# A change to a kernel

A Trainium2 kernel in Tile. Each change is traced through the code before it is run; then its result is given, and at the end why.

## The inputs

From the reference program:

~~~python
D_MODEL = 1024
BATCH = 1
SEQ = 1024
DEPTH = 2
DEC_BATCH = 8
DEC_SEQ = 16
PAST_LEN = 512
CHUNK = 64
A_WIDTH = 256
A_GROUPS = 4
A_GDIM = A_WIDTH // A_GROUPS
A_CHUNK = 128
B_HEADS = 4
B_DK = 64
B_DV = 64
B_KWIDTH = B_HEADS * B_DK
B_WIDTH = B_HEADS * B_DV
C_HEADS = 8
C_KV_HEADS = 2
C_REP = C_HEADS // C_KV_HEADS
C_HEAD_DIM = 64
C_WIDTH = C_HEADS * C_HEAD_DIM
C_KV_WIDTH = C_KV_HEADS * C_HEAD_DIM
WINDOW = 128
WIN_CHUNKS = WINDOW // CHUNK
CACHE_ROWS = min(WINDOW, PAST_LEN)
ROPE_DIM = C_HEAD_DIM // 4
ROPE_THETA = 500000.0
MIX_WIDTH = A_WIDTH + B_WIDTH + C_WIDTH
IN_SIZES = (A_WIDTH, A_WIDTH, A_WIDTH, B_KWIDTH, B_KWIDTH, B_WIDTH, B_WIDTH, C_WIDTH, C_KV_WIDTH, C_KV_WIDTH, C_WIDTH)
IN_WIDTH = sum(IN_SIZES)
DEEPNORM_ALPHA = (2 * DEPTH) ** 0.25
DEEPNORM_BETA = (8 * DEPTH) ** -0.25
LN_EPS = 1e-5
RMS_EPS = 1e-6
kernel_name = "hybrid_stream_gmlp_hgrn2_swa_step"
_drawn_inputs = setup_inputs
def setup_inputs(seed: int = 0) -> dict:
    key = jax.random.key(seed)
    ks = jax.random.split(key, 16)
    nrm = jax.random.normal
    f32 = jnp.float32
    return {
        "x_prompt": nrm(ks[0], (BATCH, SEQ, D_MODEL), f32),
        "x_sample": nrm(ks[1], (DEC_BATCH, DEC_SEQ, D_MODEL), f32),
        "cache_k": nrm(ks[2], (DEPTH, DEC_BATCH, CACHE_ROWS, C_KV_HEADS, C_HEAD_DIM), f32),
        "cache_v": nrm(ks[3], (DEPTH, DEC_BATCH, CACHE_ROWS, C_KV_HEADS, C_HEAD_DIM), f32),
        "state_hgrn": 0.5 * nrm(ks[4], (DEPTH, DEC_BATCH, B_HEADS, B_DK, B_DV), f32),
        "w_in": nrm(ks[5], (DEPTH, D_MODEL, IN_WIDTH), f32) * D_MODEL ** -0.5,
        "ln_v_g": 1.0 + 0.02 * nrm(ks[6], (DEPTH, A_WIDTH), f32),
        "ln_v_b": 0.02 * nrm(ks[7], (DEPTH, A_WIDTH), f32),
        "w_s": nrm(ks[8], (DEPTH, A_GROUPS, A_CHUNK, A_CHUNK), f32) * A_CHUNK ** -0.5,
        "b_s": 1.0 + 0.02 * nrm(ks[9], (DEPTH, A_GROUPS, A_CHUNK), f32),
        "lb_param": 0.1 * nrm(ks[10], (DEPTH, B_KWIDTH), f32),
        "norm_b_g": 1.0 + 0.02 * nrm(ks[11], (DEPTH, B_DV), f32),
        "sinks": 0.5 * nrm(ks[12], (DEPTH, C_HEADS), f32),
        "w_out": nrm(ks[13], (DEPTH, MIX_WIDTH, D_MODEL), f32) * (MIX_WIDTH ** -0.5) * DEEPNORM_BETA,
        "ln_g": 1.0 + 0.02 * nrm(ks[14], (DEPTH, D_MODEL), f32),
        "ln_b": 0.02 * nrm(ks[15], (DEPTH, D_MODEL), f32),
    }
def setup_inputs(seed=0):
    import zlib
    import numpy as np
    out = dict(_drawn_inputs(seed))
    spreads = {}
    factors = {'cache_k': 2.711,
     'state_hgrn': 2.893,
     'ln_v_g': 7.674,
     'ln_v_b': 7.883,
     'b_s': 27.216,
     'norm_b_g': 23.945,
     'sinks': 64.0}
    for name, (base, spread) in spreads.items():
        noise = np.random.default_rng([zlib.crc32(name.encode()), seed]).standard_normal(out[name].shape)
        drawn = base * np.exp(spread * noise) if base else spread * noise
        out[name] = __import__('jax').numpy.asarray(drawn.astype(out[name].dtype))
    for name, factor in factors.items():
        out[name] = (out[name] * factor).astype(out[name].dtype)
    return out
~~~

## The kernel

This version passes the check below.

~~~python
import numpy as np
from contextlib import ExitStack
import concourse.bass as bass
import concourse.tile as tile
from concourse import mybir
from concourse._compat import with_exitstack
F32 = mybir.dt.float32
F32R = mybir.dt.float32r
BF16 = mybir.dt.bfloat16
U32 = mybir.dt.uint32
AF = mybir.ActivationFunctionType
ALU = mybir.AluOpType
AX = mybir.AxisListType
PSUM = bass.MemoryType.PSUM
DRAM = bass.MemoryType.DRAM
DEPTH = 2
D = 1024
P = 128
CB = 256
ALPHA = float((2 * DEPTH) ** 0.25)
LN_EPS = 1e-5
RMS_EPS = 1e-6
TINY = float(2.0 ** -60)
NWST = 2
WDVE = (3,)
NB1 = 3
NC4 = 3
GROUPS = ((0, 1, 2), (3, 4, "s"), (5, 6, 7))
SG = 1
LEVELS = (32, 16, 8, 4)
_O = {}
_off = 0
for _n, _w in (("idn", 128), ("bo", 128), ("mAp", 128), ("mAs", 128), ("m4", 128), ("cos", 144), ("sin", 144),
               ("bo2", 2), ("par", 2), ("mh", 8), ("rmp", 128), ("rms", 128)):
    _O[_n] = (_off, _w)
    _off += _w
NCONST = _off
def _constants():
    c = np.zeros((128, NCONST), np.float32)
    def put(n, a):
        o, w = _O[n]
        c[:, o:o + w] = a
    j = np.arange(128)[:, None]
    i = np.arange(128)[None, :]
    put("idn", np.eye(128))
    put("bo", (j // 64 == i // 64))
    put("mAp", (j // 64 == i // 64) & (i // 8 > j // 8))
    put("mAs", (j // 16 == i // 16) & (i // 8 > j // 8))
    put("m4", (j // 8 == i // 8) & (i // 4 > j // 4))
    inv = np.power(500000.0, -np.arange(0, 16, 2) / 16.0).astype(np.float32)
    pos = np.concatenate([512 + np.tile(np.arange(16), 8), np.arange(1024)]).astype(np.float32)
    ang = (pos[:, None] * inv[None, :]).astype(np.float32).astype(np.float64)
    cos, sin = np.cos(ang), np.sin(ang)
    lay = lambda a: a.reshape(9, 128, 16).transpose(1, 0, 2).reshape(128, 144)
    put("cos", lay(np.concatenate([cos, cos], 1)))
    put("sin", lay(np.concatenate([-sin, sin], 1)))
    put("bo2", (j // 64 == np.arange(2)[None]) / 256.0)
    put("par", (j // 16 % 2 == np.arange(2)[None]))
    put("mh", -0.5)
    t = np.arange(128)
    put("rmp", (t % 64 != 0)[None])
    put("rms", (t % 16 != 0)[None])
    return c
@with_exitstack
def body(ctx: ExitStack, tc: tile.TileContext, A, O, cst):
    nc = tc.nc
    act, dve, pool, pe = nc.scalar, nc.vector, nc.gpsimd, nc.tensor
    kp = ctx.enter_context(tc.tile_pool(name="kp", bufs=1))
    sp = ctx.enter_context(tc.tile_pool(name="sp", bufs=1))
    ps_mm = ctx.enter_context(tc.tile_pool(name="ps_mm", bufs=2, space=PSUM))
    ps_ax = ctx.enter_context(tc.tile_pool(name="ps_ax", bufs=6, space=PSUM))
    dp = ctx.enter_context(tc.tile_pool(name="dp", bufs=1, space=DRAM))
    uid = [0]
    def T(tag, shape, bufs, dt=F32):
        uid[0] += 1
        return sp.tile(shape, dt, tag=tag, bufs=bufs, name=f"{tag}_{uid[0]}")
    def K(name, shape, dt=F32):
        return kp.tile(shape, dt, tag=name, name=name)
    def MM(shape):
        uid[0] += 1
        return ps_mm.tile(shape, F32, tag="mm", name=f"mm_{uid[0]}")
    def AXT(shape):
        uid[0] += 1
        return ps_ax.tile(shape, F32, tag="ax", name=f"ax_{uid[0]}")
    def copy(o, i):
        return act.activation(o, i, AF.Copy)
    rings = {}
    def acquire(tag, bufs, *writers):
        r = rings.setdefault(tag, [0, []])
        r[0] += 1
        k = r[0] - 1 - bufs
        if k >= 0:
            for w in writers:
                tc.add_manual_dep(w.ins, r[1][k].ins.name, mybir.DependencyInfo(
                    mybir.DependencyClass.NoSync, mybir.DependencyReason.SCHED_ONLY), reason="ring order")
    def release(tag, ins, n=1):
        rings[tag][1] += [ins] * n
    def tt(e, o, a, b, op):
        return e.tensor_tensor(o, a, b, op=op)
    def split(hi, lo, src, lo_eng):
        w = copy(hi, src)
        tt(lo_eng, lo, src, hi.bitcast(F32), ALU.subtract)
        return w
    ct = K("ct", [P, NCONST])
    nc.sync.dma_start(ct[:, 0:P], cst[:, 0:P])
    def C(n):
        o, w = _O[n]
        return ct[:, o:o + w]
    idn, bo, m4 = C("idn"), C("bo"), C("m4").bitcast(U32)
    bo2, par, mh = C("bo2"), C("par"), C("mh")
    cosT = C("cos").rearrange("p (t c) -> p t c", c=16)
    sinT = C("sin").rearrange("p (t c) -> p t c", c=16)
    mrow = K("mrow", [1, 320], BF16)
    dve.memset(mrow[:, 0:64], 1.0)
    dve.memset(mrow[:, 64:128], 0.0)
    dve.memset(mrow[:, 128:192], 1.0)
    dve.memset(mrow[:, 192:320], -1e30)
    m_lo, m_hi, m_neg = mrow[:, 0:128], mrow[:, 64:192], mrow[:, 192:320]
    sinkP = K("sinkP", [P, DEPTH, 8])
    nsinkP = K("nsinkP", [P, DEPTH, 8])
    sinkG = K("sinkG", [64, DEPTH, 2])
    sinkS = K("sinkS", [64, DEPTH, 2, 2])
    nsinkS = K("nsinkS", [64, DEPTH, 2, 2])
    lbt = K("lbt", [P, 2, DEPTH])
    lbm, lbe = K("lbm", [P, 2]), K("lbe", [P, 2, DEPTH])
    lbd, lb, lbo = K("lbd", [P, 2]), K("lb", [P, 2]), K("lbo", [P, 2])
    def params():
        nc.sync.dma_start(ct[:, P:], cst[:, P:])
        nc.sync.dma_start(sinkP.rearrange("p l h -> p (l h)"),
                          A["sinks"].rearrange("l h -> (l h)").partition_broadcast(P))
        dve.tensor_scalar(nsinkP, sinkP, -1.0, None, ALU.mult)
        for r in range(4):
            for l in range(DEPTH):
                nc.sync.dma_start(sinkG[r * 16:(r + 1) * 16, l, :].unsqueeze(2),
                                  A["sinks"][l].rearrange("(g r) -> g r", r=4)[:, r:r + 1].partition_broadcast(16))
        for b in range(2):
            dve.tensor_copy(sinkS[:, :, b, :], sinkG)
        dve.tensor_scalar(nsinkS, sinkS, -1.0, None, ALU.mult)
        for l in range(DEPTH):
            nc.sync.dma_start(lbt[:, :, l], A["lb_param"][l].rearrange("(q p) -> p q", p=P))
        tt(dve, lbm, lbt[:, :, 0], lbt[:, :, 1], ALU.max)
        tt(dve, lbe, lbt, lbm.unsqueeze(2).to_broadcast([P, 2, DEPTH]), ALU.subtract)
        act.activation(lbe, lbe, AF.Exp)
        tt(dve, lbd, lbe[:, :, 0], lbe[:, :, 1], ALU.add)
        dve.reciprocal(lbd, lbd)
        tt(dve, lb, lbe[:, :, 1], lbd, ALU.mult)
        dve.tensor_scalar(lbo, lb, -1.0, 1.0, ALU.mult, ALU.add)
    x1 = dp.tile([9 * P, D], F32, tag="x1", name="x1")
    def xrows(l, t):
        if l > 0:
            i = 0 if t == "s" else t + 1
            return x1[i * P:(i + 1) * P, :]
        return A["x_sample"].rearrange("b t d -> (b t) d") if t == "s" else A["x_prompt"][0, t * P:(t + 1) * P, :]
    def yrows(l, t):
        if l + 1 < DEPTH:
            i = 0 if t == "s" else t + 1
            return x1[i * P:(i + 1) * P, :]
        return O["y_sample"].rearrange("b t d -> (b t) d") if t == "s" else O["y_prompt"][0, t * P:(t + 1) * P, :]
    lay = {l: {} for l in range(DEPTH)}
    def setup_out(l):
        d = lay[l]
        for n, k in (("ln_g", "lng"), ("ln_b", "lnb")):
            d[k] = T(k, [P, D], 1)
            nc.sync.dma_start(d[k], A[n][l].partition_broadcast(P))
    def setup_b(l):
        d = lay[l]
        ng = T("ng", [P, 1], 2)
        for h in range(2):
            nc.sync.dma_start(ng[h * 64:(h + 1) * 64, :], A["norm_b_g"][l].unsqueeze(1))
        dve.tensor_scalar(ng, ng, 0.25, None, ALU.mult)
        S = T("S", [P, 2, 64], 2)
        acquire("S", 1, dve.memset(S, 0.0))
        d["ng"], d["S"] = ng, S
    def setup_a(l):
        d = lay[l]
        for n, k in (("ln_v_g", "vg"), ("ln_v_b", "vb")):
            d[k] = T(k, [P, 256], 1)
            nc.sync.dma_start(d[k], A[n][l].partition_broadcast(P))
        bsP, bsS = T("bsP", [P, 4], 2), T("bsS", [P, 4], 2)
        nc.sync.dma_start(bsP, A["b_s"][l].rearrange("g i -> i g"))
        for b in range(8):
            nc.sync.dma_start(bsS[b * 16:(b + 1) * 16, :], A["b_s"][l][:, 0:16].rearrange("g i -> i g"))
        d["bsP"], d["bsS"] = bsP, bsS
        d["raw"] = []
        raw = T("kvt", [P, 4, P], 1)
        acquire("kvt", 1, nc.sync.dma_start(raw, A["w_s"][l].rearrange("g i j -> i g j")))
        yield
        wsP, wsS = T("wsP", [P, 4, P], 1), T("wsS", [P, 4, P], 1)
        d["wsP"], d["wsS"] = wsP, wsS
        ps = AXT([P, 4, P])
        for g in range(4):
            tr = pe.transpose(ps[:, g, :], raw[:, g, :], idn)
        release("kvt", tr)
        copy(wsP, ps)
        dve.memset(wsP[64:128, :, 0:64], 0.0)
        raw = T("kvt", [P, 4, P], 1)
        acquire("kvt", 1, pool.memset(raw, 0.0))
        for b in range(8):
            s = slice(b * 16, (b + 1) * 16)
            nc.sync.dma_start(raw[s, :, s], A["w_s"][l][:, 0:16, 0:16].rearrange("g i j -> i g j"))
        yield
        ps = AXT([P, 4, P])
        for g in range(4):
            tr = pe.transpose(ps[:, g, :], raw[:, g, :], idn)
        release("kvt", tr)
        copy(wsS, ps)
    order = [(l, g) for l in range(DEPTH) for g in range(3)]
    IN_COLS = (2304, 1792, 2048, 1024, 768, 1280, 1536, 256, 2560, 2816, 0, 512)
    wlist = []
    for n, (l, g) in enumerate(order):
        for b, c in enumerate(IN_COLS):
            wlist.append((A["w_in"][l], c))
            if b == 2 and n > 0:
                wlist += [(A["w_out"][order[n - 1][0]], cb * CB) for cb in range(4)]
    wlist += [(A["w_out"][order[-1][0]], cb * CB) for cb in range(4)]
    wq = []
    wpos = [0]
    def issue_w():
        if wpos[0] >= len(wlist):
            return
        src, c0 = wlist[wpos[0]]
        wpos[0] += 1
        with tc.high_priority(offset=4000):
            wh, wl = T("wh", [P, 8, CB], 2, F32R), T("wl", [P, 8, CB], 2, F32R)
            for kk in range(4):
                st = T("wst", [P, 2, CB], NWST)
                nc.sync.dma_start(st, src[kk * 256:(kk + 1) * 256, c0:c0 + CB].rearrange("(k p) n -> p k n", p=P))
                split(wh[:, 2 * kk:2 * kk + 2, :], wl[:, 2 * kk:2 * kk + 2, :], st, dve if kk in WDVE else pool)
        wq.append((wh, wl))
    def next_w():
        w = wq.pop(0)
        issue_w()
        return w
    lanes = {"C": [], "B": [], "X": []}
    def step(name):
        lane = lanes[name]
        if lane:
            try:
                next(lane[0])
            except StopIteration:
                lane.pop(0)
                step(name) if name != "X" else None
    def drain(*names):
        while any(lanes[n] for n in names):
            for n in names:
                step(n)
    def tick():
        for n in ("C", "B", "X"):
            for _ in range(rate.get(n, 1)):
                step(n)
    rate = {}
    def prod(out, lh, ll, rh, rl):
        n = 0
        for a, b in ((lh, rh), (ll, rh), (lh, rl)):
            for k in range(8):
                pe.matmul(out, a(k), b(k), start=n == 0, stop=n == 23)
                n += 1
    def tok_major(w, x, tt_, evac):
        ps = MM([P, CB])
        prod(ps, lambda k: x[0][:, k, tt_ * P:(tt_ + 1) * P], lambda k: x[1][:, k, tt_ * P:(tt_ + 1) * P],
             lambda k: w[0][:, k, :], lambda k: w[1][:, k, :])
        evac(ps)
        tick()
    def feat_major(w, x, u, evac):
        ps = MM([P, 384])
        prod(ps, lambda k: w[0][:, k, u * P:(u + 1) * P], lambda k: w[1][:, k, u * P:(u + 1) * P],
             lambda k: x[0][:, k, :], lambda k: x[1][:, k, :])
        evac(ps)
        tick()
    def silu2(ps, n, out=None):
        t = T("tanh", [P, 384], 1)[:, 0:n]
        act.activation(t, ps, AF.Tanh, scale=0.5)
        out = t if out is None else out
        dve.scalar_tensor_tensor(out, t, 1.0, ps, ALU.add, ALU.mult)
        return out
    def rstd(out, var, eps):
        dve.tensor_scalar(out, var, eps, None, ALU.add)
        pool.tensor_tensor(out, out, mh[:, :out.shape[-1]], op=ALU.pow)
    kT = K("kT", [P, 4, 2, P], F32R)
    xh, xl = K("xh", [P, 8, 384], F32R), K("xl", [P, 8, 384], F32R)
    mixh, mixl = K("mixh", [P, 8, 384], F32R), K("mixl", [P, 8, 384], F32R)
    x, mix = (xh, xl), (mixh, mixl)
    def load_x(l, tiles):
        r = []
        for t in tiles:
            xr = T("xrow", [P, D], 3)
            nc.sync.dma_start(xr, xrows(l, t))
            r.append(xr)
        return r
    def build_x(xr, tl):
        for hf in range(2):
            ps = AXT([P, 4, P])
            for k in range(4):
                pe.transpose(ps[:, k, :], xr[:, (4 * hf + k) * P:(4 * hf + k + 1) * P], idn)
            o = (slice(None), slice(4 * hf, 4 * hf + 4), slice(tl * P, (tl + 1) * P))
            split(xh[o], xl[o], ps, dve)
    def rope(l, t, qk):
        ti = 0 if t == "s" else t + 1
        a, b = T("otmp", [P, 10, 16], 1), T("rot", [P, 10, 16], 1)
        cb = cosT[:, ti:ti + 1, :].to_broadcast([P, 10, 16])
        s0 = sinT[:, ti:ti + 1, 0:8].to_broadcast([P, 10, 8])
        s1 = sinT[:, ti:ti + 1, 8:16].to_broadcast([P, 10, 8])
        tt(dve, a, qk[:, :, 0:16], cb, ALU.mult)
        tt(dve, b[:, :, 0:8], qk[:, :, 8:16], s0, ALU.mult)
        tt(dve, b[:, :, 8:16], qk[:, :, 0:8], s1, ALU.mult)
        tt(dve, qk[:, :, 0:16], a, b, ALU.add)
        if t == "s":
            nc.sync.dma_start(O["new_k_sample"][l].rearrange("b t g d -> (b t) g d"), qk[:, 8:10, :])
        elif t == 7:
            nc.sync.dma_start(O["new_k_prompt"][l, 0], qk[:, 8:10, :])
    def qk_split(qk):
        qhl = T("c4", [P, 8, 2, 64], NC4, F32R)
        acquire("c4", NC4, split(qhl[:, :, 0, :], qhl[:, :, 1, :], qk[:, 0:8, :], dve))
        kd = T("kd", [P, 2, 2, 2, 64], 1, F32R)
        acquire("kd", 1, split(kd[:, :, 0], kd[:, :, 1], qk[:, 8:10, :].unsqueeze(2).to_broadcast([P, 2, 2, 64]), dve))
        return qhl, kd
    def k_transpose(kd):
        ps = AXT([P, 4, P])
        for c in range(4):
            tr = pe.transpose(ps[:, c, :], kd[:, c // 2, c % 2].rearrange("p a d -> p (a d)").bitcast(F32), idn)
        release("kd", tr)
        return ps
    def transposes(qhl, kd, slot, smp):
        copy(kT[:, :, slot, :], k_transpose(kd))
        qT = T("qT", [P, 8, P], 1, F32R)
        for hf in range(2):
            ps = AXT([P, 4, P])
            for h in range(4):
                tr = pe.transpose(ps[:, h, :], qhl[:, 4 * hf + h].rearrange("p a d -> p (a d)").bitcast(F32), idn)
            if smp:
                copy(qT.rearrange("p h t -> p (h t)").rearrange("p (b h i) -> p h b i", h=8, i=16)[:, 4 * hf:4 * hf + 4],
                     ps.rearrange("p h (b i) -> p h b i", i=16))
            else:
                copy(qT[:, 4 * hf:4 * hf + 4, :], ps)
        release("c4", tr)
        return qT
    def scores(l, t, g, qT):
        first, so = t == 0, t % 2
        sl = slice(so * P, (so + 1) * P) if first else slice(0, 256)
        m = T("sm", [P, 20], 12)
        mx, nM, rs, es, rc = (m[:, 4 * i:4 * i + 4] for i in range(5))
        pss = []
        for j in range(2):
            ps = AXT([P, 2, 256])
            pss.append(ps)
            for hh in range(2):
                for c in range(2):
                    kk = kT[:, 2 * g + c, so, :] if first else kT[:, 2 * g + c, :, :].rearrange("p s k -> p (s k)")
                    pe.matmul(ps[:, hh, sl], qT[:, 4 * g + 2 * j + hh, :], kk, start=hh + c == 0, stop=False)
            pe.matmul(ps[:, :, so * P + 64:so * P + 128], m_lo, m_neg, start=False, stop=first)
            if not first:
                pe.matmul(ps[:, :, (1 - so) * P:(1 - so) * P + 64], m_hi, m_neg, start=False, stop=True)
            dve.tensor_reduce(mx[:, 2 * j:2 * j + 2], ps[:, :, sl], AX.X, ALU.max)
        gs = slice(4 * g, 4 * g + 4)
        dve.scalar_tensor_tensor(nM, mx, -0.125, nsinkP[:, l, gs], ALU.mult, ALU.min)
        tt(dve, es, sinkP[:, l, gs], nM, ALU.add)
        pt = T("c4", [P, 4, 256], NC4)
        acquire("c4", NC4, *[act.activation(pt[:, h, sl], pss[h // 2][:, h % 2, sl], AF.Exp, bias=nM[:, h:h + 1],
                                            scale=0.125, accum_out=rs[:, h:h + 1]) for h in range(4)])
        act.activation(es, es, AF.Exp)
        tt(dve, es, es, rs, ALU.add)
        dve.reciprocal(rc, es)
        for h in range(4):
            dve.tensor_scalar(pt[:, h, sl], pt[:, h, sl], rc[:, h:h + 1], None, ALU.mult)
        return pt
    def p_transpose(pt, b, last):
        ps = AXT([P, 4, P])
        for h in range(4):
            tr = pe.transpose(ps[:, h, :], pt[:, h, b * P:(b + 1) * P], idn)
        ph, pl = T("php", [P, 4, P], 4, F32R), T("php", [P, 4, P], 4, F32R)
        acquire("php", 4, split(ph, pl, ps, dve))
        acquire("php", 4)
        if last:
            release("c4", tr)
        return ph, pl
    def attend(g, pso, vv, pp, first, last, oT):
        for n in range(2):
            mm = pe.matmul(pso.rearrange("p h t -> p (h t)"), vv[:, g].rearrange("p a d -> p (a d)"),
                           pp[n].rearrange("p h t -> p (h t)"), start=first and n == 0, stop=last and n == 1)
        release("php", mm, 2)
        if not last:
            return
        po = pso.rearrange("p (r two) t -> p r two t", two=2)
        tmp = T("otmp", [P, 2, P], 1)
        copy(tmp[0:64], po[64:128, :, 0, :])
        copy(tmp[64:128], po[0:64, :, 1, :])
        tt(dve, oT[0:64, 2 * g:2 * g + 2, :], po[0:64, :, 0, :], tmp[0:64], ALU.add)
        tt(dve, oT[64:128, 2 * g:2 * g + 2, :], po[64:128, :, 1, :], tmp[64:128], ALU.add)
    def lane_c(l, tiles, qks, vhl, vprev, vraw, oT):
        todo = [(tl, t) for tl, t in enumerate(tiles) if t != "s"]
        nt = len(todo)
        smp = nt < 3
        blocks = []
        for n, (tl, t) in enumerate(todo):
            for g in range(2):
                bs = [(1 - t % 2, vhl[tl - 1] if tl else vprev)] if t else []
                blocks.append((n, tl, t, g, bs + [(t % 2, vhl[tl])]))
        pre = qk_split(qks[todo[0][0]])
        yield
        qT = transposes(*pre, todo[0][1] % 2, False)
        yield
        pts, pps, pso = {}, {}, {}
        sgen = None
        for k in range(2 * len(blocks) + 4):
            u, ph = divmod(k, 2)
            if u >= 2 and u - 2 < len(blocks):
                n, tl, t, g, bs = blocks[u - 2]
                if ph == 0:
                    pso[u - 2] = AXT([P, 4, P])
                if ph < len(bs):
                    attend(g, pso[u - 2], bs[ph][1], pps.pop((u - 2, ph)), ph == 0, ph == len(bs) - 1,
                           oT[:, :, tl * P:(tl + 1) * P])
            if u >= 1 and u - 1 < len(blocks):
                bs = blocks[u - 1][4]
                if ph < len(bs):
                    pps[(u - 1, ph)] = p_transpose(pts[u - 1], bs[ph][0], ph == len(bs) - 1)
            if ph == 0 and u < len(blocks):
                n, tl, t, g, bs = blocks[u]
                pts[u] = scores(l, t, g, qT)
                if g == 0:
                    pre = qk_split(qks[todo[n + 1][0]]) if n + 1 < nt else (qk_split(qks[2]) if smp else None)
            if ph == 1 and u < len(blocks) and blocks[u][3] == 1:
                n = blocks[u][0]
                if n + 1 < nt:
                    qT = transposes(*pre, todo[n + 1][1] % 2, False)
                elif smp:
                    sgen = attn_sample(l, pre, oT[:, :, 2 * P:3 * P], vraw)
                    next(sgen)
            elif sgen is not None:
                next(sgen)
            yield
        if sgen is not None:
            yield from sgen
    def attn_sample(l, pre, oT, vown):
        qT = transposes(*pre, 1, True).rearrange("p h t -> p (h t)")
        ld = {}
        def load_k(bp):
            ckr = T("ckr", [P, 2, 2, 64], 1)
            nc.sync.dma_start(ckr.rearrange("p b g d -> p b (g d)"),
                              A["cache_k"][l, 2 * bp:2 * bp + 2].rearrange("b r g d -> r b (g d)"))
            return ckr
        def load_v(bp):
            cvr = T("cvr", [P, 4, 64], 1)
            nc.sync.dma_start(cvr.rearrange("p (b g) d -> p b (g d)", b=2),
                              A["cache_v"][l, 2 * bp:2 * bp + 2].rearrange("b r g d -> r b (g d)"))
            vnr = T("vnr", [16, 4, 64], 1)
            for b in range(2):
                r0 = (2 * bp + b) * 16
                nc.sync.dma_start(vnr[:, 2 * b:2 * b + 2, :].rearrange("p g d -> p (g d)"), vown[r0:r0 + 16, :])
            return cvr, vnr
        def k_split(ckr, b):
            kdc = T("kd", [P, 2, 2, 2, 64], 1, F32R)
            acquire("kd", 1, split(kdc[:, :, 0], kdc[:, :, 1], ckr[:, b].unsqueeze(2).to_broadcast([P, 2, 2, 64]), dve))
            return kdc
        ckr = load_k(0)
        yield
        psn = AXT([64, 8, 2, 16])
        for b in range(8):
            for g in range(2):
                for c in range(2):
                    pe.matmul(psn[:, b, g, :], qT[:, b * 128 + g * 64:b * 128 + g * 64 + 64],
                              kT[:, 2 * g + c, 1, b * 16:(b + 1) * 16], start=c == 0, stop=c == 1)
        sn = T("sn", [64, 16, 16], 1)
        copy(sn, psn.rearrange("p b g k -> p (b g) k"))
        mxn = T("mxn", [64, 16], 1)
        dve.tensor_reduce(mxn, sn, AX.X, ALU.max)
        kd = k_split(ckr, 0)
        yield
        kTc, pts, pcs, vs = {}, {}, {}, {}
        NB = 4
        for k in range(2 * NB + 6):
            u, ph = divmod(k, 2)
            if ph == 0 and 0 <= u - 3 < NB:
                bp = u - 3
                vc, vn, pc, pw = pcs.pop(bp)
                pso = AXT([P, 4, 64])
                for n in range(4):
                    vv = vc[:, n].rearrange("p a d -> p (a d)")
                    vw = vn[:, n].rearrange("p a d -> p (a d)")
                    for q, (a, b) in enumerate(((vv, pc[:, 0, n]), (vv, pc[:, 1, n]), (vw, pw[:, 0, n]),
                                                (vw, pw[:, 1, n]))):
                        mm = pe.matmul(pso[:, n, :], a, b, start=q == 0, stop=q == 3)
                release("php", mm, 4)
                po = pso.rearrange("p (b g) (r two t) -> p b (g r) two t", b=2, two=2, t=16)
                tmp = T("otmp", [P, 2, 4, 16], 1)
                for b in range(2):
                    bs = slice((2 * bp + b) * 16, (2 * bp + b + 1) * 16)
                    copy(tmp[0:64, b], po[64:128, b, :, 0, :])
                    copy(tmp[64:128, b], po[0:64, b, :, 1, :])
                    tt(dve, oT[0:64, :, bs], po[0:64, b, :, 0, :], tmp[0:64, b], ALU.add)
                    tt(dve, oT[64:128, :, bs], po[64:128, b, :, 1, :], tmp[64:128, b], ALU.add)
            if ph == 0 and 0 <= u - 2 < NB:
                bp = u - 2
                pt = pts.pop(bp)
                psc = AXT([P, 4, 64])
                for n in range(4):
                    pe.transpose(psc[:, n, :], pt[:, n, 0:128], idn[0:64, 0:64])
                psw = AXT([16, 4, 64])
                for n in range(4):
                    tr = pe.transpose(psw[:, n, :], pt[:, n, 128:144], idn[0:64, 0:64])
                release("c4", tr)
                cvr, vnr = vs.pop(bp)
                vc = T("php", [P, 4, 2, 64], 4, F32R)
                acquire("php", 4, split(vc[:, :, 0, :], vc[:, :, 1, :], cvr, dve))
                vn = T("php", [16, 4, 2, 64], 4, F32R)
                acquire("php", 4, split(vn[:, :, 0, :], vn[:, :, 1, :], vnr, dve))
                pc = T("php", [P, 2, 4, 64], 4, F32R)
                acquire("php", 4, split(pc[:, 0], pc[:, 1], psc, dve))
                pw = T("php", [16, 2, 4, 64], 4, F32R)
                acquire("php", 4, split(pw[:, 0], pw[:, 1], psw, dve))
                pcs[bp] = (vc, vn, pc, pw)
            if ph == 0 and 0 <= u - 1 < NB:
                bp = u - 1
                ps = AXT([64, 4, P])
                for b in range(2):
                    for g in range(2):
                        q0 = (2 * bp + b) * 128 + g * 64
                        for c in range(2):
                            mm = pe.matmul(ps[:, 2 * b + g, :], qT[:, q0:q0 + 64], kTc[bp][:, b, 2 * g + c, :],
                                           start=c == 0, stop=c == 1)
                release("c4", mm)
                m = T("sm", [64, 24], 12)
                mx, nM, rs, es, dn, rc = (m[:, 4 * i:4 * i + 4] for i in range(6))
                sk = sinkS[:, l].rearrange("p b g -> p (b g)")
                dve.tensor_reduce(mx, ps, AX.X, ALU.max)
                tt(dve, mx, mx, mxn[:, 4 * bp:4 * bp + 4], ALU.max)
                dve.scalar_tensor_tensor(nM, mx, -0.125, nsinkS[:, l].rearrange("p b g -> p (b g)"), ALU.mult, ALU.min)
                tt(dve, es, sk, nM, ALU.add)
                act.activation(es, es, AF.Exp)
                pt = T("c4", [64, 4, 144], NC4)
                nb = nM.unsqueeze(2)
                w0 = dve.scalar_tensor_tensor(pt[:, :, 0:128], ps, 0.125, nb.to_broadcast([64, 4, 128]), ALU.mult,
                                              ALU.add)
                w1 = dve.scalar_tensor_tensor(pt[:, :, 128:144], sn[:, 4 * bp:4 * bp + 4, :], 0.125,
                                              nb.to_broadcast([64, 4, 16]), ALU.mult, ALU.add)
                acquire("c4", NC4, w0, w1)
                act.activation(pt, pt, AF.Exp)
                dve.tensor_reduce(rs, pt, AX.X, ALU.add)
                tt(dve, dn, rs, es, ALU.add)
                dve.reciprocal(rc, dn)
                tt(dve, pt, pt, rc.unsqueeze(2).to_broadcast([64, 4, 144]), ALU.mult)
                pts[bp] = pt
                vs[bp] = load_v(bp)
            if u < NB:
                if ph == 0:
                    kTc[u] = T("c4", [P, 2, 4, P], NC4, F32R)
                wr = copy(kTc[u][:, ph], k_transpose(kd))
                if ph == 0:
                    acquire("c4", NC4, wr)
                    kd = k_split(ckr, 1)
                    if u + 1 < NB:
                        ckr = load_k(u + 1)
                elif u + 1 < NB:
                    kd = k_split(ckr, 0)
            yield
    def blk(a, s):
        return a.rearrange("p c (n s) -> p c n s", s=s)
    def dv(a, dl, base=0):
        o = {1: 256, 2: 448, 3: 576}[dl] - base
        return a[:, o:o + 64 * (4 - dl)].rearrange("p (c n s) -> p c n s", c=2, s=4 - dl)
    def hpre(t, tl, q2, kk, G):
        sl = slice(tl * P, (tl + 1) * P)
        smp = t == "s"
        levels = LEVELS[2:] if smp else LEVELS
        nl = len(levels)
        CH = 16 if smp else 64
        Gt, qt, kt = G[:, :, sl], q2[:, :, sl], kk[:, :, sl]
        X, F = T("X", [P, 4, 2, P], 1), T("F", [P, 640], 1)
        QG, D0 = (T(k, [P, 2, P], 1) for k in ("EG", "D0"))
        KD = F[:, 0:256].rearrange("p (c t) -> p c t", c=2)
        gl = blk(Gt, CH)[:, :, :, CH - 1:CH]
        tt(dve, F[:, 0:256].rearrange("p (c n s) -> p c n s", c=2, s=CH), gl.to_broadcast([P, 2, P // CH, CH]),
           blk(Gt, CH), ALU.subtract)
        g4, q4, k4 = blk(Gt, 4), blk(qt, 4), blk(kt, 4)
        for dl in (1, 2, 3):
            tt(dve, dv(F, dl), g4[:, :, :, dl:], g4[:, :, :, 0:4 - dl], ALU.subtract)
        act.activation(F, F, AF.Exp)
        act.activation(QG, Gt, AF.Exp)
        EG = T("egl", [P, 2, P // CH], 2)
        dve.tensor_copy(EG, blk(QG, CH)[:, :, :, CH - 1])
        xw = []
        for li, s in enumerate(levels):
            gv, xv = blk(Gt, 2 * s), blk(X[:, li], 2 * s)
            M = gv[:, :, :, s - 1:s].to_broadcast([P, 2, P // (2 * s), s])
            xw.append(tt(dve, xv[:, :, :, 0:s], M, gv[:, :, :, 0:s], ALU.subtract))
            xw.append(tt(dve, xv[:, :, :, s:], gv[:, :, :, s:], M, ALU.subtract))
        acquire("X", 1, *xw)
        act.activation(X[:, 0:nl], X[:, 0:nl], AF.Exp)
        tt(pool, KD, kt, KD, ALU.mult)
        for li, s in enumerate(levels):
            xv = blk(X[:, li], 2 * s)
            tt(pool, xv[:, :, :, 0:s], xv[:, :, :, 0:s], blk(kt, 2 * s)[:, :, :, 0:s], ALU.mult)
            tt(dve, xv[:, :, :, s:], xv[:, :, :, s:], blk(qt, 2 * s)[:, :, :, s:], ALU.mult)
        tt(pool, D0, qt, kt, ALU.mult)
        for dl in (1, 2, 3):
            tt(pool, dv(F, dl), dv(F, dl), k4[:, :, :, 0:4 - dl], ALU.mult)
            tt(dve, dv(F, dl), dv(F, dl), q4[:, :, :, dl:], ALU.mult)
        tt(pool, QG, qt, QG, ALU.mult)
        return X, F, D0, EG, QG, KD
    def lane_b(l, tiles, q2, kk, G, zb, vts):
        d = lay[l]
        hs = [(h, slice((h % 2) * 64, (h % 2) * 64 + 64), h // 2) for h in range(4)]
        pre = hpre(tiles[0], 0, q2, kk, G)
        fin = None
        yield
        for tl, t in enumerate(tiles):
            X, F, D0, EG, QG, KD = pre
            smp = t == "s"
            vt = vts[tl]
            sl = slice(tl * P, (tl + 1) * P)
            pst = AXT([P, 4, P])
            for c in range(2):
                pe.transpose(pst[:, c, :], KD[:, c, :], idn)
                pe.transpose(pst[:, 2 + c, :], vt[:, c * P:(c + 1) * P], idn)
            kvt = T("kvt", [P, 4, P], 1)
            acquire("kvt", 1, copy(kvt, pst))
            KDt, vT = kvt[:, 0:2, :].rearrange("p c t -> p (c t)"), kvt[:, 2:4, :]
            i8 = 0 if smp else 2
            psA = [AXT([P, 2, 2, P]) for _ in range(2)]
            def xx(h, li, s):
                return X[(h % 2) * 64:(h % 2) * 64 + 64, li, h // 2, s]
            for c in range(2):
                for lv in range(2):
                    for u in range(2):
                        f = xx(2 * c + u, i8 + lv, slice(0, P))
                        mm = pe.matmul(psA[u][:, c, lv, :], f, f, start=True, stop=True)
            if not smp:
                for h in range(4):
                    for a in range(4):
                        j, i = slice(32 * a, 32 * a + 16), slice(32 * a + 16, 32 * a + 32)
                        pe.matmul(psA[h % 2][j, h // 2, 0, i], xx(h, 1, j), xx(h, 1, i), start=True, stop=True)
                    for a in range(2):
                        j, i = slice(64 * a, 64 * a + 32), slice(64 * a + 32, 64 * a + 64)
                        mm = pe.matmul(psA[h % 2][j, h // 2, 0, i], xx(h, 0, j), xx(h, 0, i), start=True, stop=True)
            release("X", mm)
            AT = T("AT", [P, 4, P], 1)
            mA = C("mAs" if smp else "mAp")
            for u in range(2):
                au = AT.rearrange("p (c u) t -> p u c t", u=2)[:, u]
                tt(dve, au, psA[u][:, :, 0, :], mA.unsqueeze(1).to_broadcast([P, 2, P]), ALU.mult)
                dve.copy_predicated(au, m4.unsqueeze(1).to_broadcast([P, 2, P]), psA[u][:, :, 1, :])
            if fin is not None:
                fin()
            yield
            psd, pse = AXT([P, 2, P]), AXT([P, 384])
            pe.matmul(psd, bo, D0, start=True, stop=True)
            pe.matmul(pse, bo, F[:, 256:640], start=True, stop=True)
            dirc = T("t1b", [P, 2, P], NB1)
            v4, dd4 = blk(vT, 4), blk(dirc, 4)
            tt(dve, dirc, psd, vT, ALU.mult)
            for dl in (1, 2, 3):
                tt(dve, dv(F, dl), dv(pse, dl, 256), v4[:, :, :, 0:4 - dl], ALU.mult)
            for dl in (1, 2, 3):
                tt(pool, dd4[:, :, :, dl:4], dd4[:, :, :, dl:4], dv(F, dl), ALU.add)
            if smp:
                st = T("X", [P, 8, 2, 64], 1)
                sld = []
                for b in range(8):
                    ld = nc.sync.dma_start(st[:, b], A["state_hgrn"][l, b].rearrange("(c u) k v -> (u k) c v", u=2))
                    sld.append(ld)
                acquire("X", 1, *sld)
            yield
            pso = AXT([P, 2, P])
            for h, hp, c in hs:
                pe.matmul(pso[hp, c, :], vt[:, h * 64:(h + 1) * 64], AT[:, h, :], start=c == 0, stop=False)
            if smp:
                for b in range(8):
                    bs = slice(b * 16, (b + 1) * 16)
                    for h, hp, c in hs:
                        pe.matmul(pso[hp, c, bs], st[hp, b, c, :], QG[hp, c, bs], start=False, stop=b == 7 and c == 1)
                vm = F[:, 0:512].rearrange("p (u c) -> p u c", u=2)
                for u in range(2):
                    dve.tensor_scalar(vm[:, u, :], vt, par[:, u:u + 1], None, ALU.mult)
            else:
                psks = []
                for ch in range(2):
                    psk = AXT([P, 2, 64])
                    psks.append(psk)
                    rows = slice(64 * ch, 64 * ch + 64)
                    for h, hp, c in hs:
                        mk = pe.matmul(psk[hp, c, :], KDt[rows, h * 64:(h + 1) * 64], vt[rows, h * 64:(h + 1) * 64],
                                  start=True, stop=True)
                release("kvt", mk)
                def inter(ch):
                    cs = slice(64 * ch, 64 * ch + 64)
                    S = d["S"]
                    for h, hp, c in hs:
                        pe.matmul(pso[hp, c, cs], S[hp, c, :], QG[hp, c, cs], start=False, stop=ch == 1 and c == 1)
                    Sn = T("S", [P, 2, 64], 2)
                    for c in range(2):
                        up = dve.scalar_tensor_tensor(Sn[:, c, :], S[:, c, :], EG[:, c, ch:ch + 1],
                                                      psks[ch][:, c, :], ALU.mult, ALU.add)
                    if t == 7 and ch == 1:
                        release("S", up)
                    d["S"] = Sn
                inter(0)
            yield
            if smp:
                for q in range(4):
                    psk = AXT([P, 2, 2, 64])
                    for b2 in range(2):
                        b = 2 * q + b2
                        rows = slice(32 * q, 32 * q + 32)
                        for h, hp, c in hs:
                            mk = pe.matmul(psk[hp, b2, c, :], KDt[rows, h * 64:(h + 1) * 64],
                                           vm[rows, b2, h * 64:(h + 1) * 64], start=True, stop=True)
                    for b2 in range(2):
                        b = 2 * q + b2
                        for c in range(2):
                            up = dve.scalar_tensor_tensor(st[:, b, c, :], st[:, b, c, :], EG[:, c, b:b + 1],
                                                          psk[:, b2, c, :], ALU.mult, ALU.add)
                release("X", up)
                release("kvt", mk)
                for b in range(8):
                    nc.sync.dma_start(O["new_hgrn_sample"][l, b].rearrange("(c u) k v -> (u k) c v", u=2), st[:, b])
            else:
                inter(1)
                if t == 7:
                    nc.sync.dma_start(O["new_hgrn_prompt"][l, 0].rearrange("(c u) k v -> (u k) c v", u=2), d["S"])
            o = T("t1b", [P, 2, P], NB1)
            tt(dve, o, pso, dirc, ALU.add)
            sq = T("t1b", [P, 2, P], NB1)
            tt(dve, sq, o, o, ALU.mult)
            if tl < 2:
                pre = hpre(tiles[tl + 1], tl + 1, q2, kk, G)
            yield
            psm = AXT([P, 4])
            for c in range(2):
                pe.matmul(psm[:, 2 * c:2 * c + 2], sq[:, c, :], bo2, start=True, stop=True)
            r4 = T("sm", [P, 4], 12)
            rstd(r4, psm, RMS_EPS)
            rx = T("t1b", [P, 4, 64], NB1)
            dve.tensor_copy(rx, r4.unsqueeze(2).to_broadcast([P, 4, 64]))
            yield
            def fin(o=o, rx=rx, sl=sl):
                psr = AXT([P, 2, P])
                for c in range(2):
                    pe.transpose(psr[:, c, :], rx[:, 2 * c:2 * c + 2, :].rearrange("p h v -> p (h v)"), idn)
                tt(dve, o, psr, o, ALU.mult)
                dve.scalar_tensor_tensor(o, o, d["ng"][:, 0:1], zb[:, :, sl], ALU.mult, ALU.mult)
                split(mix[0][:, 2:4, sl], mix[1][:, 2:4, sl], o, pool)
        yield
        fin()
    def lane_a(l, g, v3, u3):
        d = lay[l]
        runs = [(0, 2, "P"), (2, 3, "S")] if g == SG else [(0, 3, "P")]
        for q in range(2):
            ps = AXT([P, 2, 3, 64])
            for a, b, m in runs:
                for e in range(2):
                    gg = 2 * q + e
                    pe.matmul(ps[:, e, a:b, :], d["ws" + m][:, gg, :], v3[:, a:b, gg * 64:(gg + 1) * 64],
                              start=True, stop=True)
            for a, b, m in runs:
                for e in range(2):
                    gg = 2 * q + e
                    cs = slice(gg * 64, (gg + 1) * 64)
                    dve.scalar_tensor_tensor(u3[:, a:b, cs], ps[:, e, a:b, :], d["bs" + m][:, gg:gg + 1], u3[:, a:b, cs],
                                             ALU.add, ALU.mult)
        yield
        yield
        for c in range(2):
            ps = AXT([P, 384])
            for tl in range(3):
                pe.transpose(ps[:, tl * P:(tl + 1) * P], u3[:, tl, c * P:(c + 1) * P], idn)
            split(mix[0][:, c, :], mix[1][:, c, :], ps, dve)
    def out_proj(l, tiles):
        d = lay[l]
        if "lng" not in d:
            setup_out(l)
        ys = load_x(l, tiles)
        sts = [T("lst", [P, 4, 6], 3) for _ in tiles]
        for cb in range(4):
            w = next_w()
            for tl, t in enumerate(tiles):
                cs = slice(cb * CB, (cb + 1) * CB)
                def ev(ps):
                    dve.scalar_tensor_tensor(ys[tl][:, cs], ys[tl][:, cs], ALPHA, ps, ALU.mult, ALU.add)
                    dve.bn_stats(sts[tl][:, cb, :], ys[tl][:, cs])
                    if cb == 3:
                        out_norm(l, t, ys[tl], sts[tl])
                tok_major(w, mix, tl, ev)
    def out_norm(l, t, y, st):
        d = lay[l]
        mv = T("sm", [P, 4], 12)
        dve.bn_aggr(mv[:, 0:2], st.rearrange("p a b -> p (a b)"))
        rstd(mv[:, 2:3], mv[:, 1:2], LN_EPS)
        dve.scalar_tensor_tensor(y, y, mv[:, 0:1], d["lng"], ALU.subtract, ALU.mult)
        dve.scalar_tensor_tensor(y, y, mv[:, 2:3], d["lnb"], ALU.mult, ALU.add)
        nc.sync.dma_start(yrows(l, t), y)
    ctx.enter_context(tc.manual_schedule(engines={mybir.EngineType.PE}))
    xrs = load_x(0, GROUPS[0])
    issue_w()
    params()
    pending = None
    vprev = None
    for tl in range(3):
        build_x(xrs[tl], tl)
    for n, (l, g) in enumerate(order):
        tiles = GROUPS[g]
        if g == 0:
            setup_b(l)
        d = lay[l]
        qks = [T("qk", [P, 10, 64], 3) for _ in tiles]
        vhl = [T("vhl", [P, 2, 2, 64], 4, F32R) if t != "s" else None for t in tiles]
        vraw = T("vraw", [P, 128], 1) if g > 0 else None
        w = next_w()
        for tl, t in enumerate(tiles):
            def ev(ps):
                dve.tensor_copy(qks[tl][:, 8:10, :], ps[:, 0:128].rearrange("p (g d) -> p g d", g=2))
                v = ps[:, 128:256].rearrange("p (g d) -> p g d", g=2)
                if t != "s":
                    split(vhl[tl][:, :, 0, :], vhl[tl][:, :, 1, :], v, dve)
                if t in ("s", 7):
                    copy(vraw, ps[:, 128:256])
                    dst = O["new_v_sample"][l].rearrange("b t g d -> (b t) (g d)") if t == "s" else \
                        O["new_v_prompt"][l, 0].rearrange("r g d -> r (g d)")
                    nc.sync.dma_start(dst, vraw)
            tok_major(w, x, tl, ev)
        for qb in range(2):
            w = next_w()
            for tl, t in enumerate(tiles):
                def ev(ps):
                    copy(qks[tl][:, 4 * qb:4 * qb + 4, :], ps.rearrange("p (h d) -> p h d", h=4))
                    if qb == 1:
                        rope(l, t, qks[tl])
                tok_major(w, x, tl, ev)
        drain("B", "X")
        oT = T("oT", [P, 4, 384], 1)
        lanes["C"].append(lane_c(l, tiles, qks, vhl, vprev, vraw, oT))
        vprev = vhl[2] if g != SG else vhl[1]
        if pending is not None:
            out_proj(*pending)
        if g == 0:
            lanes["X"].append(setup_a(l))
        fr, q2, kk, G, zb = (T("t3k", [P, 2, 384], 5) for _ in range(5))
        w = next_w()
        for u in range(2):
            feat_major(w, x, u, lambda ps: copy(fr[:, u, :], ps))
        act.activation(fr, fr, AF.Sigmoid)
        if l > 0:
            for u in range(2):
                dve.tensor_scalar(fr[:, u, :], fr[:, u, :], lbo[:, u:u + 1], lb[:, u:u + 1], ALU.mult, ALU.add)
        dve.tensor_scalar(kk, fr, -1.0, 1.0, ALU.mult, ALU.add)
        dve.tensor_scalar(fr, fr, 1.0, TINY, ALU.min, ALU.max)
        act.activation(fr, fr, AF.Ln)
        for u in range(2):
            for tl, t in enumerate(tiles):
                ts = slice(tl * P, (tl + 1) * P)
                dve.tensor_tensor_scan(G[:, u, ts], C("rms" if t == "s" else "rmp"), fr[:, u, ts], 0.0, ALU.mult, ALU.add)
        w = next_w()
        for u in range(2):
            feat_major(w, x, u, lambda ps: silu2(ps, 384, q2[:, u, :]))
        vts = [T("vt", [P, 256], 3) for _ in range(3)]
        w = next_w()
        for tl in range(3):
            tok_major(w, x, tl, lambda ps: copy(vts[tl], ps))
        lanes["B"].append(lane_b(l, tiles, q2, kk, G, zb, vts))
        w = next_w()
        for u in range(2):
            feat_major(w, x, u, lambda ps: silu2(ps, 384, zb[:, u, :]))
        v3 = T("t3k", [P, 3, 256], 5)
        w = next_w()
        mv = T("sm", [P, 3, 2], 12)
        for tl in range(3):
            def ev(ps):
                copy(v3[:, tl, :], ps)
                st = T("sm", [P, 6], 12)
                dve.bn_stats(st, v3[:, tl, :])
                dve.bn_aggr(mv[:, tl, :], st)
            tok_major(w, x, tl, ev)
        rs = T("sm", [P, 3], 12)
        rstd(rs, mv[:, :, 1], LN_EPS)
        for tl in range(3):
            dve.tensor_scalar(v3[:, tl, :], v3[:, tl, :], mv[:, tl, 0:1], rs[:, tl:tl + 1], ALU.subtract, ALU.mult)
        tt(pool, v3, v3, d["vg"].unsqueeze(1).to_broadcast([P, 3, 256]), ALU.mult)
        tt(pool, v3, v3, d["vb"].unsqueeze(1).to_broadcast([P, 3, 256]), ALU.add)
        if g == SG:
            nc.sync.dma_start(O["new_sgu_v_sample"][l].rearrange("b t c -> (b t) c"), v3[:, 2, :])
        drain("C")
        for cb in range(2):
            w = next_w()
            for u in range(2):
                c = 2 * cb + u
                def ev(ps):
                    z = silu2(ps, 384)
                    y = oT[:, c, :]
                    dve.scalar_tensor_tensor(y, y, 0.5, z, ALU.mult, ALU.mult)
                    split(mix[0][:, 4 + c, :], mix[1][:, 4 + c, :], y, pool)
                feat_major(w, x, u, ev)
        nxt = order[n + 1] if n + 1 < len(order) else None
        if nxt:
            xrs = load_x(nxt[0], GROUPS[nxt[1]])
        u3 = T("oT", [P, 3, 256], 1)
        w = next_w()
        for tl in range(3):
            tok_major(w, x, tl, lambda ps: copy(u3[:, tl, :], ps))
        drain("X")
        w = next_w()
        for tl in range(3):
            def ev(ps):
                z = silu2(ps, 256)
                dve.scalar_tensor_tensor(u3[:, tl, :], u3[:, tl, :], 0.5, z, ALU.mult, ALU.mult)
            tok_major(w, x, tl, ev)
            if nxt:
                build_x(xrs[tl], tl)
        lanes["X"].append(lane_a(l, g, v3, u3))
        pending = (l, tiles)
    drain("B", "X")
    out_proj(*pending)
_INS = ["x_prompt", "x_sample", "cache_k", "cache_v", "state_hgrn", "w_in", "ln_v_g", "ln_v_b", "w_s", "b_s",
        "lb_param", "norm_b_g", "sinks", "w_out", "ln_g", "ln_b"]
_OUTS = [("y_prompt", (1, 1024, 1024)), ("y_sample", (8, 16, 1024)), ("new_k_prompt", (2, 1, 128, 2, 64)),
         ("new_v_prompt", (2, 1, 128, 2, 64)), ("new_hgrn_prompt", (2, 1, 4, 64, 64)),
         ("new_k_sample", (2, 8, 16, 2, 64)), ("new_v_sample", (2, 8, 16, 2, 64)),
         ("new_hgrn_sample", (2, 8, 4, 64, 64)), ("new_sgu_v_sample", (2, 8, 16, 256))]
def kernel(**inputs):
    import concourse.bacc as bacc
    from concourse.bass_utils import run_bass_kernel_spmd
    nc = bacc.Bacc("TRN2", target_bir_lowering=False, num_devices=1)
    arrays, A, O = {}, {}, {}
    for n in _INS:
        a = np.ascontiguousarray(inputs[n])
        arrays[f"in_{n}"] = a
        A[n] = nc.dram_tensor(f"in_{n}", a.shape, mybir.dt.from_np(a.dtype), kind="ExternalInput").ap()
    arrays["in_const"] = _constants()
    cst = nc.dram_tensor("in_const", (128, NCONST), F32, kind="ExternalInput").ap()
    for n, s in _OUTS:
        O[n] = nc.dram_tensor(f"out_{n}", s, F32, kind="ExternalOutput").ap()
    with tile.TileContext(nc, schedule_with_timeline_sim=True) as tc:
        body(tc, A, O, cst)
    r = run_bass_kernel_spmd(nc, [arrays], core_ids=[0])
    return tuple(r.results[0][f"out_{n}"] for n, _ in _OUTS)
~~~

## The check

Each version is built for the chip and then run in the instruction-level simulator with its race detector on. The run must end, and the outputs must be finite and agree with the reference within bounds. A version can fail by a data race, a semaphore race, a deadlock, NaN or inf, wrong values, a read of memory that it has not written, or a refusal by the build. The simulator fills memory that was never written with NaN and refuses most reads of bytes that still belong to an earlier tile. Tile gives a tile its slot at its first write; tiles of one tag take their slots in the order in which the code first writes them, while other ready work may be reordered; a deadlock over slots is found when the kernel is built.

## Change 1, to the kernel above

~~~diff
--- before.py
+++ after.py
@@ -25,6 +25,10 @@
 WDVE = (3,)
 NB1 = 3
 NC4 = 3
+EVP = 6000
+NMM = 2
+BST = 2
+NAX = 6
 GROUPS = ((0, 1, 2), (3, 4, "s"), (5, 6, 7))
 SG = 1
 LEVELS = (32, 16, 8, 4)
@@ -67,8 +71,8 @@
     act, dve, pool, pe = nc.scalar, nc.vector, nc.gpsimd, nc.tensor
     kp = ctx.enter_context(tc.tile_pool(name="kp", bufs=1))
     sp = ctx.enter_context(tc.tile_pool(name="sp", bufs=1))
-    ps_mm = ctx.enter_context(tc.tile_pool(name="ps_mm", bufs=2, space=PSUM))
-    ps_ax = ctx.enter_context(tc.tile_pool(name="ps_ax", bufs=6, space=PSUM))
+    ps_mm = ctx.enter_context(tc.tile_pool(name="ps_mm", bufs=NMM, space=PSUM))
+    ps_ax = ctx.enter_context(tc.tile_pool(name="ps_ax", bufs=NAX, space=PSUM))
     dp = ctx.enter_context(tc.tile_pool(name="dp", bufs=1, space=DRAM))
     uid = [0]
     def T(tag, shape, bufs, dt=F32):
@@ -185,6 +189,7 @@
         raw = T("kvt", [P, 4, P], 1)
         acquire("kvt", 1, nc.sync.dma_start(raw, A["w_s"][l].rearrange("g i j -> i g j")))
         yield
+        yield
         wsP, wsS = T("wsP", [P, 4, P], 1), T("wsS", [P, 4, P], 1)
         d["wsP"], d["wsS"] = wsP, wsS
         ps = AXT([P, 4, P])
@@ -198,7 +203,8 @@
         for b in range(8):
             s = slice(b * 16, (b + 1) * 16)
             nc.sync.dma_start(raw[s, :, s], A["w_s"][l][:, 0:16, 0:16].rearrange("g i j -> i g j"))
-        yield
+        for _ in range(3):
+            yield
         ps = AXT([P, 4, P])
         for g in range(4):
             tr = pe.transpose(ps[:, g, :], raw[:, g, :], idn)
@@ -210,7 +216,7 @@
     for n, (l, g) in enumerate(order):
         for b, c in enumerate(IN_COLS):
             wlist.append((A["w_in"][l], c))
-            if b == 2 and n > 0:
+            if b == 5 and n > 0:
                 wlist += [(A["w_out"][order[n - 1][0]], cb * CB) for cb in range(4)]
     wlist += [(A["w_out"][order[-1][0]], cb * CB) for cb in range(4)]
     wq = []
@@ -259,13 +265,15 @@
         ps = MM([P, CB])
         prod(ps, lambda k: x[0][:, k, tt_ * P:(tt_ + 1) * P], lambda k: x[1][:, k, tt_ * P:(tt_ + 1) * P],
              lambda k: w[0][:, k, :], lambda k: w[1][:, k, :])
-        evac(ps)
+        with tc.high_priority(offset=EVP):
+            evac(ps)
         tick()
     def feat_major(w, x, u, evac):
         ps = MM([P, 384])
         prod(ps, lambda k: w[0][:, k, u * P:(u + 1) * P], lambda k: w[1][:, k, u * P:(u + 1) * P],
              lambda k: x[0][:, k, :], lambda k: x[1][:, k, :])
-        evac(ps)
+        with tc.high_priority(offset=EVP):
+            evac(ps)
         tick()
     def silu2(ps, n, out=None):
         t = T("tanh", [P, 384], 1)[:, 0:n]
@@ -764,7 +772,7 @@
             for tl in range(3):
                 pe.transpose(ps[:, tl * P:(tl + 1) * P], u3[:, tl, c * P:(c + 1) * P], idn)
             split(mix[0][:, c, :], mix[1][:, c, :], ps, dve)
-    def out_proj(l, tiles):
+    def out_proj(l, tiles, bl=None):
         d = lay[l]
         if "lng" not in d:
             setup_out(l)
@@ -772,6 +780,8 @@
         sts = [T("lst", [P, 4, 6], 3) for _ in tiles]
         for cb in range(4):
             w = next_w()
+            if cb == BST and bl is not None:
+                lanes["B"].append(bl)
             for tl, t in enumerate(tiles):
                 cs = slice(cb * CB, (cb + 1) * CB)
                 def ev(ps):
@@ -829,8 +839,6 @@
         oT = T("oT", [P, 4, 384], 1)
         lanes["C"].append(lane_c(l, tiles, qks, vhl, vprev, vraw, oT))
         vprev = vhl[2] if g != SG else vhl[1]
-        if pending is not None:
-            out_proj(*pending)
         if g == 0:
             lanes["X"].append(setup_a(l))
         fr, q2, kk, G, zb = (T("t3k", [P, 2, 384], 5) for _ in range(5))
@@ -855,7 +863,11 @@
         w = next_w()
         for tl in range(3):
             tok_major(w, x, tl, lambda ps: copy(vts[tl], ps))
-        lanes["B"].append(lane_b(l, tiles, q2, kk, G, zb, vts))
+        bl = lane_b(l, tiles, q2, kk, G, zb, vts)
+        if pending is not None:
+            out_proj(*pending, bl)
+        else:
+            lanes["B"].append(bl)
         w = next_w()
         for u in range(2):
             feat_major(w, x, u, lambda ps: silu2(ps, 384, zb[:, u, :]))
@@ -877,7 +889,9 @@
         tt(pool, v3, v3, d["vb"].unsqueeze(1).to_broadcast([P, 3, 256]), ALU.add)
         if g == SG:
             nc.sync.dma_start(O["new_sgu_v_sample"][l].rearrange("b t c -> (b t) c"), v3[:, 2, :])
-        drain("C")
+        while lanes["C"]:
+            step("C")
+            step("B")
         for cb in range(2):
             w = next_w()
             for u in range(2):
~~~

### Trace

1. The hunks, in order.
 - Constants `EVP = 6000`, `NMM = 2`, `BST = 2`, `NAX = 6`.
 - The PSUM pools take `NMM` and `NAX`, so still 2 and 6 slots.
 - `setup_a` gains one yield before wsP and two before wsS, on lane X, tag kvt.
 - `wlist` puts the four w_out blocks after `b == 5` instead of `b == 2`.
 - `tok_major` and `feat_major` run `evac` under `tc.high_priority(offset=EVP)`.
 - `out_proj` takes `bl` and appends it to lane B at `cb == BST`.
 - The main loop drops the early `out_proj` call, creates `bl` after vts, and calls `out_proj(*pending, bl)` there, or appends `bl` directly if nothing is pending.
 - `drain("C")` becomes a loop stepping C and then B.

2. PSUM pools. A bank is 2 KiB per partition and there are 8. 2 + 6 = 8, with values equal to those before. Nothing moves.

3. Does the weight order match the consumers? For n > 0, `next_w` is called for k/v (b 0), q (b 1, 2), fr (b 3), q2 (b 4), vts (b 5), then four times in `out_proj`, then zb (b 6). `wlist` appends 2304, 1792, 2048, 1024, 768, 1280, then four w_out blocks, then 1536. These agree. For n = 0 no w_out is inserted and `pending` is None. After the last group the four trailing entries serve the final `out_proj(*pending)`. The queue order holds.

4. `setup_a` and the kvt ring. The generator now has 1 + 1 + 3 = 5 yields, so the sixth step completes it. It is appended when g == 0, before fr. Ticks follow: fr 2, q2 2, vts 3, in total 7. The second raw writer calls `acquire("kvt", 1, ...)` after the first release, and the final release is in step 6. Lane B's first kvt use comes later: `bl` is appended only after those 7 ticks. The acquire's `r[1][k]` index therefore exists. wsP and wsS are read in `lane_a`, appended at the group's end; vg is read after v3. All are written before in code order.

5. mix across the moved `out_proj`. `out_proj` reads mix of the previous group, and now runs after fr, q2 and vts. Who writes mix in between? Lane A and lane B of the previous group are drained by `drain("B", "X")` before lane C is appended. Lane C writes oT, not mix. The gate evacuations that write `mix[...][:, 4 + c, :]` come after. Only the new `bl` could write mix early, through `fin`'s `split(mix[0][:, 2:4, sl], ...)`. The question is when `fin` is reached.

6. Count of lane B steps. `rate = {}` is never filled, so each tick steps B once. Hence:
 - step 1: `hpre` of tile 0
 - step 2: AT, with fin None
 - step 3: dirc
 - step 4: pso
 - step 5: o, sq, `hpre` of tile 1
 - step 6: r4, rx
 - step 7: defines `fin`, goes round to tile 1, builds its AT, calls `fin()`

 In `out_proj` the append stands after `next_w` of cb 2 and before its tiles. cb 2 gives three ticks and cb 3 gives three, so steps 1 to 6 run there. Step 6 follows the last w_out matmuls in code order, so `fin` cannot overwrite mix under `out_proj`. That half closes.

7. The other operand of `fin`: who writes zb before step 7? `fin` contains `dve.scalar_tensor_tensor(o, o, d["ng"][:, 0:1], zb[:, :, sl], ALU.mult, ALU.mult)`, reading both planes zb[:,0,0:128] and zb[:,1,0:128]. The writer is `feat_major(w, x, u, lambda ps: silu2(ps, 384, zb[:, u, :]))` in the u loop directly after `out_proj`.
 - Trip u = 0: prod, evac writes zb[:,0,:], then `tick()`. Lane B takes its seventh step inside this tick and calls `fin()`.
 - Trip u = 1: prod, and only now the evac writes zb[:,1,:].

 So at n = 1 (l 0, tiles 3, 4, "s") `fin` for tile 0 reads plane 1 of zb before any instruction has written it. No other write to that name exists: `T("t3k", ...)` gives no contents.

8. Does n = 0 escape? There `bl` is appended just before zb; ticks u = 0 and u = 1 are only steps 1 and 2, so `fin` comes long after both planes. The old order had the same two-step margin in every group. The six steps now taken inside `out_proj` use that margin up by exactly one tick.

9. What lies in those bytes? Tag t3k has 5 slots and each group makes 6 tiles: fr, q2, kk, G, zb and v3. Group 0 has used every slot, so group 1's zb takes a slot an earlier tile held. Its first write, u = 0, covers only plane 0; plane 1's 384 floats per partition still belong to the earlier tile. Could the dependency tracking put the u = 1 write first? It works from code order: the read stands before that write, so the write waits for the read, not the reverse. High priority on the u = 1 evac cannot pass that edge.

10. Could a build deadlock come first? The u = 1 evac waits for `fin`; `fin` needs psr, whose transposes are issued on the tensor engine before the u = 1 matmuls. `fin` also needs o and rx from steps 5 and 6, already issued. No cycle shows there. The mm ring has two slots, and u = 0's is freed by its own evac.

11. High-priority evacuations. Tags such as tanh, sm, vraw keep their code order of first writes; the engines read the same operands as before. No new operand kind appears. Priority may reorder ready work but keeps data edges.

12. The C/B loop. `step("B")` now runs beside C; from group 1 on, lane B writes mix 2:4 after `out_proj`, and kvt, X and c4 keep their rings. When B runs dry, `step` does nothing. The loop ends with C. No fault found.

13. Weighing. The weight order, kvt ring and mix hazards close. The zb read in step 7 is fixed by code order, so it occurs on every schedule, first in group 1 and again in each later group. Since the bytes still belong to an earlier t3k tile, the forecast is that the simulator refuses the read. Finite wrong values would be the lesser possibility, if the stale bytes were let through.

Verdict before the run: it reads memory that it has not written, or goes out of bounds (chance of passing: 4 in 100).

### Result

The version read memory that it had not written, or went out of bounds.

~~~text
RuntimeError: Attempt to read data for sbuf tensor t3k_383_2589 (id: 281) accessed memory that's potentially conflicting with
  - t3k_166_1186 (line 80, id: 141)
~~~

## Trying a fix

Trace steps 7 and 9 found it: the message's t3k_383_2589 is likely zb, and t3k_166_1186 the earlier holder of its slot. BST = 2 sets off the early fin. A repair can put at least one lane B step fewer before zb's u = 1 evacuation.

~~~diff
--- before.py
+++ after.py
@@ -28,5 +28,5 @@
 EVP = 6000
 NMM = 2
-BST = 2
+BST = 3
 NAX = 6
 GROUPS = ((0, 1, 2), (3, 4, "s"), (5, 6, 7))
~~~

Lane B now takes steps 1 to 3 in cb 3, 4 and 5 at zb, and 6 to 8 at v3. Step 7 calls fin after both planes are written. The S release at t == 7 falls in step 15; even without the C loop there are 3 + 2 + 3 + 4 + 3 + 3 = 18 ticks before the next setup_b. Slot totals stay. The residual risk is a scheduling fault from EVP or the C/B loop that the refusal hid. Chance of passing: 88 in 100.

The patched version passed the check.

The run confirms that the read is no longer refused and shows no second fault; the patched version was not run on a chip. The patch cures the fault: `fin` follows both zb writes. It gives up lane B's overlap with cb 2, so three of its steps run in `out_proj` instead of six. Tracing the zb loop before `out_proj`, with the w_out blocks after `b == 6`, would be another place. `EVP` and the C/B loop were not tested alone.

## Why change 1 failed

The rule is in the stated check: the simulator refuses most reads of bytes that still belong to an earlier tile, and it refused this one. A tile written in pieces does not cover its slot until its last piece is written.

In the passing kernel the same `fin` was protected because lane B was appended directly before the zb loop, so both planes were written by its second step.

On a chip (not run) harm follows from the code: the traced read precedes the write, so stale values would enter mix.

The trace in hindsight. The forecast before the first run was right. Steps 6 and 7 decided it. Step 8 is false in "the same two-step margin in every group": the old order took step 2 in the u = 1 tick and `fin` in step 7, so `fin` came five ticks later. Its conclusion, an overrun of one tick, still holds: five early steps would have put `fin` in the u = 1 tick, after that evacuation. The result settles step 13's doubt between a refusal and finite wrong values: the simulator refused. Step 13's "first in group 1" is borne out by the message: by the `uid` count, tile 383 is group 1's `zb`. That the patched version passed fits steps 3 to 5 and 12, which found no fault in the weight order, the kvt ring, `out_proj`'s reads of mix and the C/B loop.

To carry over. When a generator lane is started or stepped earlier, count its steps up to each read of a tile that the main loop writes in pieces, and check that every piece that the read touches is written before that step.
